# A change to a kernel

A Trainium2 kernel in Tile for eight cores. Each change is traced through the code before it is run; then its result is given, and at the end why.

## The inputs

From the reference program:

~~~python
D_MODEL = 1024
BATCH = 1
SEQ = 512
DEPTH = 2
N_EVEN = (DEPTH + 1) // 2
N_ODD = DEPTH // 2
ATTN_HEADS = 4
QK_DIM = 64
V_DIM = 2 * QK_DIM
ATTN_WIDTH = ATTN_HEADS * V_DIM
Q_BLOCK = 128
LRU_WIDTH = D_MODEL // 2
LRU_HEADS = 4
LRU_HEAD_DIM = LRU_WIDTH // LRU_HEADS
CONV_WIDTH = 4
LRU_C = 8.0
LRU_MIN_RAD = 0.9
LRU_MAX_RAD = 0.999
Q_COLS = ATTN_HEADS * 2 * QK_DIM
K_COLS = ATTN_HEADS * 2 * QK_DIM
V_COLS = ATTN_WIDTH
IN_COLS = Q_COLS + K_COLS + V_COLS + 2 * LRU_WIDTH
MIX_WIDTH = ATTN_WIDTH + LRU_WIDTH
FOURIER_GROUPS = 4
FOURIER_GROUP_DIM = D_MODEL // FOURIER_GROUPS
D_FF = -(-8 * D_MODEL // (3 * 256)) * 256
EPS = 1e-6
kernel_name = 'hybrid_diffattn_rglru_fnet_encoder'
_drawn_inputs = setup_float32
def setup_float32(seed: int = 0) -> dict:
    key = jax.random.key(0)
    ks = jax.random.split(key, 24)
    f32 = jnp.float32
    D = D_MODEL
    nrm = lambda k, shape, s: jax.random.normal(k, shape, f32) * s
    gain = lambda k, shape: 1.0 + 0.05 * jax.random.normal(k, shape, f32)
    rad2 = jax.random.uniform(ks[20], (N_EVEN, 2, LRU_WIDTH), f32,
                              LRU_MIN_RAD ** 2, LRU_MAX_RAD ** 2)
    a0 = jnp.sqrt(rad2)
    return {
        'x': jax.random.normal(ks[0], (BATCH, SEQ, D), f32),
        'ln_mix_pre': gain(ks[1], (DEPTH, D)),
        'ln_mix_post': gain(ks[2], (DEPTH, D)),
        'ln_ffn_pre': gain(ks[3], (DEPTH, D)),
        'ln_ffn_post': gain(ks[4], (DEPTH, D)),
        'w_in': nrm(ks[5], (N_EVEN, D, IN_COLS), D ** -0.5),
        'w_mix_out': nrm(ks[6], (N_EVEN, MIX_WIDTH, D), MIX_WIDTH ** -0.5),
        'lambda_q1': nrm(ks[7], (N_EVEN, QK_DIM), 0.1),
        'lambda_k1': nrm(ks[8], (N_EVEN, QK_DIM), 0.1),
        'lambda_q2': nrm(ks[9], (N_EVEN, QK_DIM), 0.1),
        'lambda_k2': nrm(ks[10], (N_EVEN, QK_DIM), 0.1),
        'attn_subln': gain(ks[11], (N_EVEN, V_DIM)),
        'conv_w': nrm(ks[12], (N_EVEN, CONV_WIDTH, LRU_WIDTH), CONV_WIDTH ** -0.5),
        'conv_b': nrm(ks[13], (N_EVEN, LRU_WIDTH), 0.01),
        'lru_w_a': nrm(ks[14], (N_EVEN, 2, LRU_HEADS, LRU_HEAD_DIM, LRU_HEAD_DIM), LRU_HEAD_DIM ** -0.5),
        'lru_b_a': nrm(ks[15], (N_EVEN, 2, LRU_WIDTH), 0.01),
        'lru_w_i': nrm(ks[16], (N_EVEN, 2, LRU_HEADS, LRU_HEAD_DIM, LRU_HEAD_DIM), LRU_HEAD_DIM ** -0.5),
        'lru_b_i': nrm(ks[17], (N_EVEN, 2, LRU_WIDTH), 0.01),
        'lru_lambda': jnp.log(a0) - jnp.log1p(-a0),
        'w_fourier_out': nrm(ks[18], (N_ODD, D, D), D ** -0.5),
        'w_ffn_gate': nrm(ks[19], (DEPTH, D, D_FF), D ** -0.5),
        'w_ffn_up': nrm(ks[21], (DEPTH, D, D_FF), D ** -0.5),
        'w_ffn_down': nrm(ks[22], (DEPTH, D_FF, D), D_FF ** -0.5),
    }
def setup_float32(seed=0):
    import zlib
    import numpy as np
    out = dict(_drawn_inputs(seed))
    spreads = {}
    factors = {'lambda_q2': 5.371,
     'lambda_k2': 26.618,
     'lru_b_a': 51.938,
     'lru_b_i': 31.575,
     'lambda_q1': 64.0,
     'lambda_k1': 64.0}
    for name, (base, spread) in spreads.items():
        noise = np.random.default_rng([zlib.crc32(name.encode()), seed]).standard_normal(out[name].shape)
        drawn = base * np.exp(spread * noise) if base else spread * noise
        out[name] = __import__('jax').numpy.asarray(drawn.astype(out[name].dtype))
    for name, factor in factors.items():
        out[name] = (out[name] * factor).astype(out[name].dtype)
    return out
def setup_inputs():
    return {k: jnp.asarray(v).astype(jnp.bfloat16) for k, v in setup_float32(0).items()}
~~~

## The kernel

This version passes the check below.

~~~python
import numpy as np
import ml_dtypes
import concourse.bass as bass
from concourse import mybir
BF = mybir.dt.bfloat16
F32 = mybir.dt.float32
I16 = mybir.dt.int16
ACT = mybir.ActivationFunctionType
OP = mybir.AluOpType
GROUPS = [list(range(8))]
ALL = ("core_a", "core_b", "hbm")
def input_shard_spec():
    return {
        "w_ffn_gate": (None, None, ALL),
        "w_ffn_up": (None, None, ALL),
    }
def _bf(a):
    return np.ascontiguousarray(a).astype(ml_dtypes.bfloat16)
def _tables():
    p = np.arange(128)
    t = {}
    t["c_id"] = _bf(np.eye(128))
    per = np.zeros((8, 128, 131))
    for c in range(8):
        for m in range(128):
            per[c, 64 * (c % 2) + m % 64, m] = 1.0
        per[c, :, 128] = 8.0 * 2.0 ** (-2.0 * (c // 2 + 1))
        per[c, :, 129 + c % 2] = 1.0
    t["c_per"] = _bf(per)
    d = np.arange(256)
    ang = 2 * np.pi * ((d[:, None] * d[None, :]) % 256) / 256.0
    fd = np.zeros((128, 2, 2, 256))
    for c in range(2):
        fd[:, c, 0, :] = np.cos(ang)[128 * c : 128 * c + 128] / 16.0
        fd[:, c, 1, :] = -np.sin(ang)[128 * c : 128 * c + 128] / 16.0
    t["c_fd"] = _bf(fd)
    fs = np.zeros((8, 128, 4, 128))
    for c in range(8):
        s = 64 * c + np.arange(64)
        q = np.arange(4)[None, :]
        tt = 64 * (p[:, None] // 16) + 32 * (q // 2) + 2 * (p[:, None] % 16) + q % 2
        a = 2 * np.pi * ((tt[:, :, None] * s[None, None, :]) % 512) / 512.0
        fs[c, :, :, :64] = np.cos(a) / np.sqrt(512.0)
        fs[c, :, :, 64:] = np.sin(a) / np.sqrt(512.0)
    t["c_fs"] = _bf(fs)
    return t
def kernel(tc, ins, outs):
    nc = tc.nc
    with (
        tc.sbuf_pool(name="const", bufs=1) as cp,
        tc.sbuf_pool(name="wts", bufs=1) as wp,
        tc.sbuf_pool(name="work", bufs=1) as sp,
        tc.psum_pool(name="ps", bufs=1) as pp,
        nc.allow_non_contiguous_dma(reason="small strided parameter loads"),
        nc.allow_low_precision(reason="bf16 activations"),
        tc.manual_schedule(
            engines={
                mybir.EngineType.PE,
                mybir.EngineType.Activation,
                mybir.EngineType.SP,
                mybir.EngineType.DVE,
            }
        ),
    ):
        _emit(tc, nc, ins, outs[0], cp, wp, sp, pp)
def _emit(tc, nc, ins, out, cp, wp, sp, pp):
    act, ve, pe, gp = nc.scalar, nc.vector, nc.tensor, nc.gpsimd
    tab = {k: nc.inline_tensor(v, name=k) for k, v in _tables().items()}
    def bank(k, dt=F32):
        return pp.tile([128, 512] if dt == F32 else [128, 1024], dt, name=f"bk{k}", tag=f"bk{k}")
    def load(o, i):
        return nc.sync.dma_start(out=o, in_=i)
    def sload(o, i):
        return nc.gpsimd.dma_start(out=o, in_=i)
    def table(name):
        act.preload_act_table_set(name)
    def after(later, earlier):
        tc.add_manual_dep(
            later.ins,
            earlier.ins.name,
            mybir.DependencyInfo(mybir.DependencyClass.Sync, mybir.DependencyReason.DATA),
        )
    NLE, EXPS, SILU = "natural_log_exp_and_others", "exp_and_others", "silu_and_others"
    x = ins["x"]
    w_in = ins["w_in"]
    xin = [sp.tile([128, 1024], BF, name=f"xin{i}", tag=f"A{i}") for i in range(4)]
    for i in range(4):
        load(xin[i][:], x[0, 128 * i : 128 * i + 128, :])
    ident = cp.tile([128, 128], BF, name="ident")
    act.dma_start(out=ident[:], in_=tab["c_id"][:, :])
    ident = ident[:]
    rows0 = cp.tile([16, 128], BF, name="rows0")
    act.dma_start(out=rows0[:], in_=ins["ln_mix_pre"][:, :].rearrange("l (c p) -> (l c) p", p=128))
    table(NLE)
    it = sp.tile([128, 896], mybir.dt.int32, name="it", tag="pT")
    gp.iota(it[:], pattern=[[-1, 896]], base=384, channel_multiplier=1)
    wz = cp.tile([128, 512], BF, name="wz")
    ve.memset(wz[:], 0.0)
    rows = cp.tile([8, 128], BF, name="rows")
    rows2 = cp.tile([32, 128], BF, name="rows2")
    ve.memset(rows2[:], 0.0)
    eps = cp.tile([128, 1], F32, name="eps")
    ve.memset(eps[:], 1e-6)
    identf = cp.tile([128, 128], F32, name="identf")
    ones = cp.tile([128, 128], BF, name="ones")
    ve.memset(ones[:], 1.0 / 128.0)
    tiny = cp.tile([128, 1], F32, name="tiny")
    ve.memset(tiny[:], 5.5e-20)
    xr = sp.tile([128, 516], BF, name="xr")
    ve.memset(xr[:], 0.0)
    def warm(n, rhs=None, k=7):
        ps = bank(k)
        for _ in range(n):
            if rhs is None:
                pe.matmul(ps[:], wz[:, 0:128], wz[:], start=True, stop=True)
            else:
                pe.matmul(ps[:, 0 : rhs.shape[-1]], wz[:, 0:128], rhs, start=True, stop=True)
    pid = nc.partition_id()
    head = pid // 2
    par = pid % 2
    def wcol(t, start, n):
        return load(t, w_in[0, :, bass.ds(start, n)].rearrange("(k p) n -> p k n", p=128))
    wxr = wp.tile([128, 8, 128], BF, name="wxr")
    wqk = wp.tile([128, 8, 128], BF, name="wqk")
    wyg = wp.tile([128, 8, 64], BF, name="wyg")
    wv = wp.tile([128, 8, 128], BF, name="wv")
    wcol(wxr[:], head * 128 + 1536, 128)
    wcol(wqk[:, :, 0:64], pid * 64, 64)
    wcol(wqk[:, :, 64:128], pid * 64 + 512, 64)
    wcol(wyg[:], pid * 64 + 2048, 64)
    last_mix = wcol(wv[:], head * 128 + 1024, 128)
    lam4 = cp.tile([128, 4, 64], BF, name="lam4")
    for k, nm in enumerate(("lambda_q1", "lambda_k1", "lambda_q2", "lambda_k2")):
        load(lam4[:, k, :], ins[nm][0:1, :].to_broadcast([128, 64]))
    per = cp.tile([128, 131], BF, name="per")
    sload(rows[0:4, :], ins["conv_w"][0, :, bass.ds(head * 128, 128)])
    for k, nm in ((7, "lru_lambda"), (5, "lru_b_a"), (6, "lru_b_i")):
        sload(
            rows[k : k + 1, :].rearrange("o (d p) -> o d p", d=2),
            ins[nm][0:1, :, bass.ds(pid * 64, 64)],
        )
    sload(rows[4:5, :], ins["conv_b"][0:1, bass.ds(head * 128, 128)])
    sload(per[:], tab["c_per"][bass.ds(pid, 1), :, :].rearrange("o p c -> (o p) c"))
    sel = per[:, 0:128]
    wa = wp.tile([128, 2, 64], BF, name="wa")
    wi = wp.tile([128, 2, 64], BF, name="wi")
    for t, nm in ((wa, "lru_w_a"), (wi, "lru_w_i")):
        src = ins[nm][0, :, :, :, :].rearrange("d h p c -> d (h p) c")
        sload(t[:], src[:, bass.ds(head * 128, 128), bass.ds(par * 64, 64)].rearrange("d p c -> p d c"))
    sload(rows2[0:16, :], ins["ln_ffn_pre"][:, :].rearrange("l (c p) -> (l c) p", p=128))
    sload(rows2[16:17, :], ins["attn_subln"][0:1, :])
    wmo, gpost = {}, {}
    xres = [sp.tile([128, 256], BF, name=f"xres{f}") for f in range(2)]
    for l in range(2):
        for nm in ("ln_mix_post", "ln_ffn_post"):
            gpost[nm, l] = cp.tile([128, 256], BF, name=f"{nm}{l}")
    def load_xres(f, k):
        load(xres[f][32 * k : 32 * k + 32, :], x[0, bass.ds(pid * 64 + 32 * f, 32), 256 * k : 256 * k + 256])
    def load_gpost(nm, l, k):
        load(
            gpost[nm, l][32 * k : 32 * k + 32, :],
            ins[nm][l : l + 1, 256 * k : 256 * k + 256].to_broadcast([32, 256]),
        )
    src = ins["w_mix_out"][0, 512:1024, :].rearrange("(p q) c -> p q c", q=4)
    for q in range(4):
        wmo[4 + q] = wp.tile([128, 1024], BF, name=f"wmo{4 + q}", tag=f"wmo{4 + q}")
        load(wmo[4 + q][:], src[:, q, :])
        load_xres(0, q)
    for h in range(4):
        wmo[h] = wp.tile([128, 1024], BF, name=f"wmo{h}", tag=f"wmo{h}")
        load(wmo[h][:], ins["w_mix_out"][0, 128 * h : 128 * h + 128, :])
        load_xres(1, h)
    wg, wu, wd = {}, {}, {0: {}, 1: {}}
    paced = []
    def pace(ld, dep=None):
        if dep is not None:
            after(ld, dep)
        elif len(paced) >= 4:
            after(ld, paced[-4])
        paced.append(ld)
    def load_gu(l):
        for nm, dct in (("w_ffn_gate", wg), ("w_ffn_up", wu)):
            t = wp.tile([128, 8, 352], BF, name=f"{nm}{l}")
            src = ins[nm][l, :, :].rearrange("(k p) n -> p k n", p=128)
            dct[l] = t
            n = 2 if l == 0 else 4
            for c in range(n):
                cs = slice(8 // n * c, 8 // n * (c + 1))
                ld = load(t[:, cs, :], src[:, cs, :])
                if l == 1:
                    pace(ld)
                elif nm == "w_ffn_gate":
                    for k in range(2):
                        load_gpost("ln_mix_post", 0, 2 * c + k)
    CH = [(t, r) for t in range(3) for r in range(8)]
    def load_down(l, chunks, tag=None, dep=None):
        gated = dep is not None
        for n, (t, r) in enumerate(chunks):
            m = 128 if t < 2 else 96
            tg = tag[n] if tag else f"wd{t}_{r}"
            pool = sp if tg[0] in "AC" else wp
            w = pool.tile([128, 1024], BF, name=f"wd{l}_{t}_{r}", tag=tg)
            ld = load(w[0:m, :], ins["w_ffn_down"][l, 352 * r + 128 * t : 352 * r + 128 * t + m, :])
            if l == 1 or gated:
                pace(ld, dep if n < 3 else None)
            wd[l][t, r] = w
    load_gu(0)
    for n, (nm, l) in enumerate((("ln_ffn_post", 0), ("ln_mix_post", 1), ("ln_ffn_post", 1))):
        for c in range(2):
            load_down(0, CH[2 * n + c : min(5, 2 * n + c + 1)])
            for k in range(2):
                load_gpost(nm, l, 2 * c + k)
    def rsqrt(o, v, scale=1.0, bias=None):
        act.activation(o, v, ACT.Ln, bias=eps[:] if bias is None else bias, scale=scale)
        return act.activation(o, o, ACT.Exp, scale=-0.5)
    hnT = [sp.tile([128, 8, 256], BF, name=f"hnT{h}", tag=f"C{h}") for h in range(2)]
    jka = sp.tile([128, 512], BF, name="jka")
    jkd = sp.tile([128, 512], BF, name="jkd")
    ssq = sp.tile([128, 2, 4], F32, name="ssq")
    r0 = sp.tile([128, 4], F32, name="r0")
    pts = [[bank(2 * h + c, BF) for c in range(2)] for h in range(2)]
    bias = cp.tile([128, 896], F32, name="bias")
    ve.scalar_tensor_tensor(bias[:], it[:], -1.0, it[:], OP.mult, OP.min)
    warm(6)
    def stats(i):
        act.activation(jka[:], xin[i][:, 0:512], ACT.Square, accum_out=ssq[:, 0, i : i + 1])
        ve.tensor_tensor_reduce(
            jkd[:], xin[i][:, 512:1024], xin[i][:, 512:1024], 1.0, 0.0, OP.mult, OP.add, ssq[:, 1, i : i + 1]
        )
    def tpose(i):
        for k in range(8):
            o = 256 * (k % 4) + 128 * (i % 2)
            pe.transpose(pts[i // 2][k // 4][:, o : o + 128], xin[i][:, 128 * k : 128 * k + 128], ident)
    cols0 = cp.tile([128, 16], F32, name="cols0")
    gmix = [cols0[:, 0:8], cols0[:, 8:16]]
    def evac(h):
        for k in range(4):
            act.activation(
                hnT[h][:, k, :], pts[h][0][:, 256 * k : 256 * k + 256], ACT.Copy, scale=gmix[0][:, k : k + 1]
            )
        ve.tensor_tensor(
            hnT[h][:, 4:8, :],
            pts[h][1][:].rearrange("p (k t) -> p k t", k=4),
            gmix[0][:, 4:8].unsqueeze(2).to_broadcast([128, 4, 256]),
            OP.mult,
        )
    stats(0)
    tpose(0)
    pc = bank(7, BF)
    pe.transpose(pc[:, 0:16], rows0[:], ident[0:16, 0:16])
    stats(1)
    ve.tensor_copy(cols0[:], pc[:, 0:16])
    ve.tensor_copy(identf[:], ident)
    tpose(1)
    stats(2)
    evac(0)
    tpose(2)
    tpose(3)
    stats(3)
    ve.tensor_tensor(ssq[:, 0, :], ssq[:, 0, :], ssq[:, 1, :], OP.add)
    rsqrt(r0[:], ssq[:, 0, :], 1.0 / 1024.0)
    evac(1)
    def proj(w, m, ps, h):
        for k in range(8):
            pe.matmul(ps[0:m, 256 * h : 256 * h + 256], w[:, k, :], hnT[h][:, k, :], start=(k == 0), stop=(k == 7))
    ps_xr, ps_qk = bank(4), bank(5)
    proj(wxr, 128, ps_xr, 0)
    ps_b = bank(7)
    for i in range(4):
        pe.matmul(
            ps_b[:, 128 * i : 128 * i + 128],
            r0[:, i : i + 1].to_broadcast([128, 128]),
            identf[:],
            start=True,
            stop=True,
        )
    pc = bank(0, BF)
    pe.transpose(pc[:, 0:8], rows[:], ident[0:8, 0:8])
    proj(wxr, 128, ps_xr, 1)
    proj(wqk, 128, ps_qk, 0)
    rB = sp.tile([128, 512], F32, name="rB", tag="xnA")
    act.activation(rB[:], ps_b[:], ACT.Copy)
    cols = cp.tile([128, 8], F32, name="cols")
    ve.tensor_copy(cols[:], pc[:, 0:8])
    cwf, cbf, lf = cols[:, 0:4], cols[:, 4:5], cols[:, 5:8]
    hb = cp.tile([128, 2], F32, name="hb")
    la = cp.tile([128, 4], F32, name="la")
    ls4 = cp.tile([128, 2], F32, name="ls4")
    ve.tensor_scalar(la[:, 0:1], lf[:, 2:3], 0.0, None, OP.min)
    ve.scalar_tensor_tensor(la[:, 1:2], la[:, 0:1], 2.0, lf[:, 2:3], OP.mult, OP.subtract)
    act.activation(la[:, 1:2], la[:, 1:2], ACT.Exp)
    act.activation(la[:, 1:2], la[:, 1:2], ACT.Ln, bias=1.0)
    table(EXPS)
    diag = cp.tile([128, 4, 128], BF, name="diag")
    ve.tensor_tensor(
        diag[:],
        ident.unsqueeze(1).to_broadcast([128, 4, 128]),
        cwf.unsqueeze(2).to_broadcast([128, 4, 128]),
        OP.mult,
    )
    ve.tensor_tensor(xr[:, 2:514], ps_xr[:], rB[:], OP.mult)
    slope = cp.tile([128, 1], F32, name="slope")
    ve.tensor_copy(slope[:], per[:, 128:129])
    ve.tensor_scalar(bias[:], bias[:], slope[:, 0:1], None, OP.mult)
    ve.tensor_scalar(hb[:], lf[:, 0:2], 0.5, None, OP.mult)
    ve.tensor_sub(ls4[:, 0:1], la[:, 0:1], la[:, 1:2])
    ve.tensor_scalar(ls4[:, 1:2], ls4[:, 0:1], -4.0, None, OP.mult)
    ve.tensor_scalar(ls4[:, 0:1], ls4[:, 0:1], 4.0, None, OP.mult)
    ps_c = bank(6)
    for jj in range(4):
        pe.matmul(ps_c[:], diag[:, jj, :], xr[:, jj : jj + 512], start=(jj == 0), stop=(jj == 3))
    xc = sp.tile([128, 512], BF, name="xc")
    act.activation(xc[:], ps_c[:], ACT.Identity, bias=cbf)
    lt = cp.tile([128, 64], F32, name="lt")
    lv = cp.tile([128, 6], F32, name="lv")
    for k in range(2):
        ve.tensor_tensor_reduce(
            lt[:], lam4[:, 2 * k, :], lam4[:, 2 * k + 1, :], 1.0, 0.0, OP.mult, OP.add, lv[:, k : k + 1]
        )
    act.activation(lv[:, 0:2], lv[:, 0:2], ACT.Exp)
    gp.tensor_tensor(lv[:, 2:3], lv[:, 0:1], lv[:, 1:2], OP.subtract)
    gp.tensor_scalar(lv[:, 2:3], lv[:, 2:3], 0.2, None, OP.add)
    proj(wqk, 128, ps_qk, 1)
    kT = sp.tile([64, 512], BF, name="kT")
    qT = sp.tile([64, 512], BF, name="qT")
    ve.tensor_tensor(kT[:], ps_qk[64:128, :], rB[64:128, :], OP.mult)
    ve.tensor_tensor(qT[:], ps_qk[0:64, :], rB[0:64, :], OP.mult)
    mx = sp.tile([128, 4], F32, name="mx")
    sm = sp.tile([128, 4], F32, name="sm")
    pn, pex, s = {}, {}, {}
    def score(i):
        ps_s = bank(i)
        pe.matmul(ps_s[:], qT[:, 128 * i : 128 * i + 128], kT[:], start=True, stop=True)
        s[i] = sp.tile([128, 512], F32, name=f"s{i}", tag=f"s{i}")
        ve.tensor_tensor_reduce(
            s[i][:], ps_s[:], bias[:, 384 - 128 * i : 896 - 128 * i], 1.0, -3.0e38, OP.add, OP.max, mx[:, i : i + 1]
        )
    def gate(w0, w1, bk):
        ps = bank(bk)
        pe.matmul(ps[0:64, :], w0, xc[:], start=True, stop=True)
        pe.matmul(ps[64:128, :], w1, xc[:, ::-1], start=True, stop=True)
        return ps
    ps_r = gate(wa[:, 0, :], wa[:, 1, :], 4)
    ps_i = gate(wi[:, 0, :], wi[:, 1, :], 7)
    ps_x2 = gate(sel[:, 0:64], sel[:, 64:128], 6)
    tr = sp.tile([128, 512], F32, name="tr")
    ti = sp.tile([128, 512], F32, name="ti")
    av = sp.tile([128, 512], F32, name="av")
    th = sp.tile([128, 512], F32, name="th")
    a2 = sp.tile([128, 512], F32, name="a2")
    y = sp.tile([64, 512], F32, name="y")
    y2 = sp.tile([64, 512], F32, name="y2")
    gl = sp.tile([64, 512], F32, name="gl")
    C = [slice(0, 256), slice(256, 512)]
    act.activation(tr[:], ps_r[:], ACT.Tanh, bias=hb[:, 0:1], scale=0.5)
    act.activation(av[:], tr[:], ACT.Exp, bias=ls4[:, 0:1], scale=ls4[:, 0:1])
    act.activation(th[:], tr[:], ACT.Tanh, bias=ls4[:, 1:2], scale=ls4[:, 1:2])
    act.activation(ti[:], ps_i[:], ACT.Tanh, bias=hb[:, 1:2], scale=0.5)
    for i in range(4):
        score(i)
        if i % 2:
            ve.tensor_scalar(mx[:, i - 1 : i + 1], mx[:, i - 1 : i + 1], -0.125, None, OP.mult)
    ps_yg = bank(5)
    proj(wyg, 64, ps_yg, 0)
    proj(wyg, 64, ps_yg, 1)
    gp.tensor_tensor(a2[:], av[:], av[:], OP.mult)
    ve.tensor_tensor(y[:], ps_yg[0:64, :], rB[0:64, :], OP.mult)
    def softmax_exp(i):
        pex[i] = sp.tile([128, 512], BF, name=f"pe{i}")
        act.activation(
            pex[i][:], s[i][:], ACT.Exp, bias=mx[:, i : i + 1], scale=0.125, accum_out=sm[:, i : i + 1]
        )
    def softmax_norm(i):
        ve.reciprocal(sm[:, i : i + 1], sm[:, i : i + 1])
        pn[i] = sp.tile([128, 512], BF, name=f"pn{i}")
        ve.tensor_scalar(pn[i][:], pex[i][:], sm[:, i : i + 1], None, OP.mult)
    ve.scalar_tensor_tensor(lv[:, 3:4], lv[:, 2:3], -1.0, lv[:, 2:3], OP.mult, OP.max)
    ve.tensor_scalar(lv[:, 3:4], lv[:, 3:4], 1.0, None, OP.max)
    ve.reciprocal(lv[:, 3:4], lv[:, 3:4])
    gp.tensor_tensor(lv[:, 4:5], lv[:, 2:3], per[:, 130:131], OP.mult)
    gp.tensor_tensor(lv[:, 4:5], per[:, 129:130], lv[:, 4:5], OP.subtract)
    gp.tensor_tensor(lv[:, 4:5], lv[:, 4:5], lv[:, 3:4], OP.mult)
    gp.tensor_tensor(lv[:, 5:6], lv[:, 3:4], lv[:, 3:4], OP.mult)
    gp.tensor_scalar(lv[:, 5:6], lv[:, 5:6], 1e-6, None, OP.mult)
    softmax_exp(0)
    softmax_exp(1)
    gp.tensor_scalar(a2[:], a2[:], 1.0, None, OP.add)
    gp.tensor_tensor(th[:], a2[:], th[:], OP.mult)
    softmax_exp(2)
    act.activation(y2[:], y[:], ACT.Square, scale=0.21145920643)
    ps_v = bank(0)
    for i in range(4):
        for k in range(8):
            pe.matmul(
                ps_v[:, 128 * i : 128 * i + 128],
                hnT[i // 2][:, k, 128 * (i % 2) : 128 * (i % 2) + 128],
                wv[:, k, :],
                start=(k == 0),
                stop=(k == 7),
            )
    pc = bank(7, BF)
    pe.transpose(pc[:, 0:32], rows2[:], ident[0:32, 0:32])
    v = sp.tile([128, 4, 128], BF, name="v")
    pT = sp.tile([128, 4, 512], BF, name="pT", tag="pT")
    def p_trans(i):
        pt = bank((1, 2, 3, 4)[i], BF)
        for kc in range(4):
            pe.transpose(pt[:, 128 * kc : 128 * kc + 128], pn[i][:, 128 * kc : 128 * kc + 128], ident)
        return pt
    def p_evac(i, pt):
        ve.tensor_copy(pT[:, :, 128 * i : 128 * i + 128], pt[:, 0:512].rearrange("p (k q) -> p k q", k=4))
    softmax_norm(0)
    pt0 = p_trans(0)
    ve.scalar_tensor_tensor(y2[:], y2[:], 1.0, y[:], OP.add, OP.mult)
    ve.tensor_tensor(
        v[:], ps_v[:].rearrange("p (k q) -> p k q", k=4), r0[:].unsqueeze(2).to_broadcast([128, 4, 128]), OP.mult
    )
    softmax_exp(3)
    act.activation(y2[:], y2[:], ACT.Tanh, scale=0.7978845608028654)
    table(NLE)
    softmax_norm(1)
    pt1 = p_trans(1)
    ve.scalar_tensor_tensor(ti[:], ti[:], 1.0, ps_x2[:], OP.add, OP.mult)
    softmax_norm(2)
    pt2 = p_trans(2)
    p_evac(0, pt0)
    p_evac(1, pt1)
    softmax_norm(3)
    pt3 = p_trans(3)
    gp.tensor_scalar(gl[:], y2[:], 1.0, 0.5, OP.add, OP.mult)
    gp.tensor_tensor(gl[:], gl[:], y[:], OP.mult)
    quad = cp.tile([128, 128], F32, name="quad")
    q32 = cp.tile([128, 32], F32, name="q32")
    gp.tensor_tensor(q32[:], ident[:, 0:32], ident[:, 32:64], OP.add)
    gp.tensor_tensor(q32[:], q32[:], ident[:, 64:96], OP.add)
    gp.tensor_tensor(q32[:], q32[:], ident[:, 96:128], OP.add)
    gp.tensor_scalar(
        quad[:].rearrange("p (k m) -> p k m", k=4),
        q32[:].unsqueeze(1).to_broadcast([128, 4, 32]),
        1.0 / 1024.0,
        None,
        OP.mult,
    )
    sq = sp.tile([128, 512], F32, name="sq", tag="a2")
    hh = sp.tile([128, 512], F32, name="hh", tag="tr")
    for n, c in enumerate(C):
        act.activation(sq[:, c], th[:, c], ACT.Ln, scale=0.25, bias=tiny[:])
        act.activation(sq[:, c], sq[:, c], ACT.Exp, scale=0.5)
    ps_o = bank(5)
    def o_mm(i):
        q = slice(128 * i, 128 * i + 128)
        for kc in range(4):
            pe.matmul(ps_o[:, q], v[:, kc, :], pT[:, kc, q], start=(kc == 0), stop=(kc == 3))
    o_mm(0)
    o_mm(1)
    for i, pt in ((2, pt2), (3, pt3)):
        act.activation(
            pT[:, :, 128 * i : 128 * i + 128], pt[:, 0:512].rearrange("p (k q) -> p k q", k=4), ACT.Copy
        )
        o_mm(i)
    for n, c in enumerate(C):
        gp.tensor_tensor(sq[:, c], sq[:, c], ti[:, c], OP.mult)
        ve.tensor_tensor_scan(
            hh[:, c], av[:, c], sq[:, c], 0.0 if n == 0 else hh[:, 255:256], OP.mult, OP.add
        )
    hs_ = sp.tile([64, 512], F32, name="hs_", tag="ti")
    rsend = sp.tile([64, 8, 64], BF, name="rsend")
    rsf = rsend[:].rearrange("p s f -> p (s f)")
    back = hh[64:128, ::-1]
    for eng, c in ((gp, slice(288, 512)), (ve, slice(0, 288))):
        ve.tensor_tensor(hs_[:, c], hh[0:64, c], back[:, c], OP.add)
        sent = eng.tensor_tensor(rsf[:, c], hs_[:, c], gl[:, c], OP.mult)
    cols2 = cp.tile([128, 32], F32, name="cols2")
    ve.tensor_copy(cols2[:], pc[:, 0:32])
    gffn = [cols2[:, 0:8], cols2[:, 8:16]]
    sg = cp.tile([128, 1], F32, name="sg")
    ve.tensor_scalar(sg[:], cols2[:, 16:17], 0.8, None, OP.mult)
    osend = sp.tile([128, 8, 64], BF, name="osend")
    act.activation(osend[:].rearrange("p s f -> p (s f)"), ps_o[:], ACT.Copy, scale=lv[:, 4:5])
    orecv = sp.tile([128, 8, 64], BF, name="orecv")
    rrecv = sp.tile([128, 4, 64], BF, name="rrecv")
    def exchange(items):
        with tc.collective(replica_groups=GROUPS, shared_outs=[o for o, _, _ in items], sems=len(items)) as cc:
            sems = list(cc.sems)
            for (o, i, kw), rs in zip(items, sems):
                inc = cc.remote_dma_broadcast_einops(o, i, remote_sem=rs, **kw)
                cc.wait_inc(rs, inc, acquire=[o])
    exchange(
        [
            (orecv[:], osend[:], dict(rearrange="R p S f -> S p R f")),
            (rrecv[:], rsend[:], dict(rearrange="R (p q) S f -> S (R p) q f", sizes={"q": 4})),
        ]
    )
    load_down(0, CH[5:14], dep=sent)
    warm(4, k=2)
    ps_0 = bank(1)
    s2 = []
    for f in range(2):
        S0 = sp.tile([128, 1], F32, name=f"S0{f}")
        act.activation(jka[:, 0:256], xres[f][:], ACT.Square, accum_out=S0[:])
        pe.matmul(ps_0[:, f : f + 1], quad[:], S0[:], start=True, stop=True)
        s2.append(sp.tile([128, 1], F32, name=f"s2_in{f}"))
    warm(2, k=2)
    def coltile(ps, lhsT, w, first, last):
        for k in range(4):
            i = pe.matmul(
                ps[32 * k : 32 * k + 32, 0:256], lhsT, w[:, 256 * k : 256 * k + 256], start=first, stop=last
            )
        return i
    ps_m = [bank(6), bank(7)]
    od = sp.tile([128, 4, 64], F32, name="od")
    ov = orecv[:].rearrange("p (h m) f -> p h m f", m=2)
    ve.tensor_tensor(od[:], ov[:, :, 0, :], ov[:, :, 1, :], OP.add)
    osq = sp.tile([128, 256], BF, name="osq")
    act.activation(osq[:], od[:].rearrange("p h f -> p (h f)"), ACT.Square)
    ps_n = bank(3)
    pe.matmul(ps_n[:, 0:256], ones[:], osq[:], start=True, stop=True)
    for k in range(4):
        coltile(ps_m[0], rrecv[:, k, 0:32], wmo[4 + k], k == 0, False)
    orr = sp.tile([128, 256], F32, name="orr")
    rsqrt(orr[:], ps_n[:, 0:256], bias=lv[:, 5:6])
    on = sp.tile([128, 256], BF, name="on")
    ve.scalar_tensor_tensor(on[:], od[:].rearrange("p h f -> p (h f)"), sg[:], orr[:], OP.mult, OP.mult)
    for f in range(2):
        ve.tensor_scalar(s2[f][:], ps_0[:, f : f + 1], 1e-6, None, OP.add)
    for k in range(4):
        i = coltile(ps_m[1], rrecv[:, k, 32:64], wmo[4 + k], k == 0, False)
    for f in range(2):
        for k in range(4):
            coltile(ps_m[f], on[:, 64 * k + 32 * f : 64 * k + 32 * f + 32], wmo[k], False, k == 3)
    class Row:
        def __init__(self, f, ps, g, xold, s2, name, last=False):
            self.f, self.ps, self.g, self.xold, self.s2, self.last = f, ps, g, xold, s2, last
            self.name = f"{name}{f}"
            self.S = sp.tile([128, 4], F32, name="S_" + self.name)
            self.sc = sp.tile([128, 8], F32, name="sc_" + self.name)
            self.r1 = self.sc[:, 0:1]
        def sums(self):
            self.scaled()
            self.products()
        def scaled(self):
            S, f = self.S, self.f
            self.w = w = sp.tile([128, 256], F32, name="w_" + self.name, tag=f"s{2 + f}")
            sq = (jka[:, 0:256], self.ps[:, 0:256], ACT.Square)
            if self.last:
                act.activation(*sq, accum_out=S[:, 0:1])
            ve.tensor_tensor(w[:], self.ps[:, 0:256], self.g[:], OP.mult)
            if not self.last:
                act.activation(*sq, accum_out=S[:, 0:1])
        def products(self):
            S, w = self.S, self.w
            if not self.last:
                for k, (o, m) in enumerate(((self.xold, 2.0), (w, 1.0))):
                    ve.tensor_tensor_reduce(
                        jkd[:, 0:256], w[:], o[:], m, 0.0, OP.mult, OP.add, S[:, 2 + k : 3 + k]
                    )
        def means(self):
            psr, self.psq = bank(2 + 2 * self.f), bank(3 + 2 * self.f)
            pe.matmul(psr[:, 0:1], quad[:], self.S[:, 0:1], start=True, stop=True)
            if not self.last:
                pe.matmul(self.psq[:, 0:2], quad[:], self.S[:, 2:4], start=True, stop=True)
            rsqrt(self.r1, psr[:, 0:1])
        def update(self):
            sc, r1, s2 = self.sc, self.r1, self.s2
            ve.tensor_copy(sc[:, 4:5], self.psq[:, 0:1])
            ve.scalar_tensor_tensor(sc[:, 1:2], self.psq[:, 1:2], r1, sc[:, 4:5], OP.mult, OP.add)
            rsqrt(sc[:, 3:4], sc[:, 1:2], scale=r1, bias=s2)
            self.x = sp.tile([128, 256], F32, name="xn_" + self.name, tag=f"xn{self.name[0:2]}{self.f}")
            ve.scalar_tensor_tensor(self.x[:], self.w[:], r1, self.xold[:], OP.mult, OP.add)
            ve.scalar_tensor_tensor(sc[:, 2:3], sc[:, 1:2], r1, s2, OP.mult, OP.add)
            self.hn = sp.tile([128, 256], BF, name="hn_" + self.name, tag=f"hn{self.f}")
            self.hn_op = ve.tensor_scalar(self.hn[:], self.x[:], sc[:, 3:4], None, OP.mult)
            self.s2new = sc[:, 2:3]
    def gather_T(row, g, l):
        f = row.f
        items, rcv = [], []
        pt = bank(1 if f == 0 else 5, BF)
        for j in range(2):
            pe.transpose(pt[:, 128 * j : 128 * j + 128], row.hn[:, 128 * j : 128 * j + 128], ident)
        for j in range(2):
            snd = sp.tile([128, 4, 32], BF, name=f"snd{l}{f}{j}", tag=f"snd{f}{j}")
            row.sent = ve.tensor_tensor(
                snd[:],
                pt[:, 128 * j : 128 * j + 128].rearrange("p (k f) -> p k f", k=4),
                g.rearrange("p (k j) -> p j k", j=2)[:, j, :].unsqueeze(2).to_broadcast([128, 4, 32]),
                OP.mult,
            )
            rcv.append(sp.tile([128, 8, 4, 32], BF, name=f"rcv{l}{f}{j}", tag=f"rcv{f}{j}"))
            items.append((rcv[j][:], snd[:], dict(repeat="R p k f -> S p R k f")))
        exchange(items)
        return rcv
    M = (128, 128, 96)
    def gate_up(l, f, rcv, hook):
        W = (wg[l], wu[l])
        P = [(j, k) for j in range(2) for k in range(4)]
        h01 = sp.tile([128, 8, 2, 32], BF, name=f"h01_{l}{f}", tag=f"h01_{f}")
        h2 = sp.tile([128, 8, 32], BF, name=f"h2_{l}{f}", tag=f"h2_{f}")
        g01 = sp.tile([128, 8, 2, 32], BF, name=f"g01_{l}{f}", tag=f"g01_{f}")
        g2 = sp.tile([128, 8, 32], BF, name=f"g2_{l}{f}", tag=f"g2_{f}")
        for t in range(3):
            m = M[t]
            ps = [bank(2 * t), bank(2 * t + 1)]
            def mm(kd, n):
                j, k = P[n]
                return pe.matmul(
                    ps[kd][0:m, 0:256],
                    W[kd][:, 2 * k + j, 128 * t : 128 * t + m],
                    rcv[j][:, :, k, :],
                    start=(n == 0),
                    stop=(n == 7),
                )
            for n in range(4):
                for kd in range(2):
                    i = mm(kd, n)
                hook(t, n, i)
            for kd in range(2):
                for n in range(4, 8):
                    i = mm(kd, n)
            hook(t, 7, i)
            sg_ = sp.tile([128, 256], F32, name=f"sg{l}{t}{f}", tag=("s0", "s1", "th")[t])
            act.activation(sg_[0:m, :], ps[0][0:m, 0:256], ACT.Silu)
            ve.tensor_tensor(
                (h01[:, :, t, :] if t < 2 else h2[0:m, :, :]),
                sg_[0:m, :].rearrange("p (s f) -> p s f", s=8),
                ps[1][0:m, 0:256].rearrange("p (s f) -> p s f", s=8),
                OP.mult,
            )
        a2a = dict(rearrange="R p S f -> S p R f")
        exchange(
            [
                (g01[:].rearrange("p s t f -> p s (t f)"), h01[:].rearrange("p s t f -> p s (t f)"), a2a),
                (g2[0:96, :, :], h2[0:96, :, :], a2a),
            ]
        )
        return [g01[:, :, 0, :], g01[:, :, 1, :], g2[0:96, :, :]]
    def down(l, f, hr, hook=None):
        pd = bank(6 + f)
        for n, (t, r) in enumerate(CH):
            i = coltile(pd, hr[t][:, r, :], wd[l][t, r][0 : M[t], :], n == 0, n == 23)
            if hook:
                hook(n, i)
        return pd
    wf = []
    fs = wp.tile([128, 4, 128], BF, name="fs")
    fd = wp.tile([128, 2, 2, 256], BF, name="fd")
    def loads0(i):
        load_down(0, CH[14:], dep=i)
        pace(load(fs[:], tab["c_fs"][bass.ds(pid, 1), :, :, :].rearrange("o p q c -> (o p) q c")))
        pace(load(fd[:], tab["c_fd"][:, :, :, :]))
        for k in range(8):
            t = wp.tile([128, 1024], BF, name=f"wf{k}", tag=f"wmo{k}")
            pace(load(t[:], ins["w_fourier_out"][0, 128 * k : 128 * k + 128, :]))
            wf.append(t)
        load_gu(1)
    def loads1(i):
        load_down(1, CH[8:], dep=i)
    def block(l, ps, g, xold, s2, name, loads):
        A = Row(0, ps[0], g, xold[0], s2[0], name)
        B = Row(1, ps[1], g, xold[1], s2[1], name)
        A.sums()
        A.means()
        B.scaled()
        warm((6, 7)[l], k=0)
        A.update()
        rA = gather_T(A, gffn[l], l)
        loads(A.sent)
        B.products()
        warm(5, k=0)
        B.means()
        B.update()
        table(SILU)
        rB = []
        def hook(t, n, i):
            if (t, n) == (0, 7):
                rB.extend(gather_T(B, gffn[l], l))
        hA = gate_up(l, 0, rA, hook)
        hB = gate_up(l, 1, rB, lambda t, n, i: None)
        table(NLE)
        pA = down(l, 0, hA)
        return A, B, pA, hB
    def after_ffn(l, A, B, pA, hB, last):
        g = gpost["ln_ffn_post", l]
        C = Row(0, pA, g, A.x, A.s2new, f"f{l}", last)
        C.sums()
        pB = down(l, 1, hB, lambda n, i: C.means() if n == (5 if last else 12) else None)
        return C, Row(1, pB, g, B.x, B.s2new, f"f{l}", last)
    A, B, pA, hB = block(0, ps_m, gpost["ln_mix_post", 0], xres, [s2[0][:], s2[1][:]], "m0", loads0)
    fdg = [sp.tile([128, 4, 2, 256], BF, name=f"fdg{h}", tag=f"C{h}") for h in range(2)]
    for k in range(8):
        ve.tensor_scalar(fdg[k // 4][:, k % 4, :, :], fd[:, k % 2, :, :], gmix[1][:, k : k + 1], None, OP.mult)
    A, B = after_ffn(0, A, B, pA, hB, False)
    def gather_F(row):
        f = row.f
        xg = [sp.tile([128, 2, 2, 256], BF, name=f"xg{f}{j}", tag=f"rcv{f}{j}") for j in range(2)]
        exchange(
            [
                (
                    xg[k // 2][:, k % 2, :, :],
                    row.hn[32 * k : 32 * k + 32, :],
                    dict(repeat="R (p q) c -> S (R p) q c", sizes={"q": 2}),
                )
                for k in range(4)
            ]
        )
        return xg
    ps_p = [bank(k) for k in range(4)]
    pqT = sp.tile([128, 8, 128], BF, name="pqT")
    def seq_mix(f, xg):
        for k in range(4):
            for e in range(2):
                for q in range(2):
                    i = pe.matmul(
                        ps_p[k][:, 128 * e : 128 * e + 128],
                        xg[k // 2][:, k % 2, q, 128 * e : 128 * e + 128],
                        fs[:, 2 * f + q, :],
                        start=(f == e == q == 0),
                        stop=(f == e == q == 1),
                    )
            if f == 1:
                dst = pqT[:, 2 * k : 2 * k + 2, :].rearrange("p k c -> p (k c)")
                if k % 2 == 0:
                    ve.tensor_copy(dst, ps_p[k][:, 0:256])
                else:
                    act.activation(dst, ps_p[k][:, 0:256], ACT.Copy)
        return i
    A.update()
    xgA = gather_F(A)
    B.sums()
    warm(3, k=4)
    B.means()
    warm(3, k=4)
    B.update()
    xgB = gather_F(B)
    i = seq_mix(0, xgA)
    load_down(1, CH[:4], tag=["A0", "A1", "A2", "A3"], dep=i)
    load_down(1, CH[4:8])
    warm(3, k=4)
    seq_mix(1, xgB)
    fT = sp.tile([128, 8, 64], BF, name="fT")
    for hf in range(2):
        psf = bank(4 + hf)
        for kk in range(4):
            k = 4 * hf + kk
            gq, e = k // 2, k % 2
            for n in range(4):
                c, cs = n // 2, n % 2
                pe.matmul(
                    psf[:, 64 * kk : 64 * kk + 64],
                    fdg[gq // 2][:, 2 * (gq % 2) + c, cs, 128 * e : 128 * e + 128],
                    pqT[:, 2 * gq + c, 64 * cs : 64 * cs + 64],
                    start=(n == 0),
                    stop=(n == 3),
                )
        dst = fT[:, 4 * hf : 4 * hf + 4, :].rearrange("p k c -> p (k c)")
        if hf == 0:
            ve.tensor_copy(dst, psf[:, 0:256])
        else:
            act.activation(dst, psf[:, 0:256], ACT.Copy)
    ps_f = [bank(6), bank(7)]
    for f in range(2):
        for k in range(8):
            coltile(ps_f[f], fT[:, k, 32 * f : 32 * f + 32], wf[k], k == 0, k == 7)
    A, B, pA, hB = block(
        1, ps_f, gpost["ln_mix_post", 1], [A.x, B.x], [A.s2new, B.s2new], "m1", loads1
    )
    A, B = after_ffn(1, A, B, pA, hB, True)
    for row in (A, B):
        f = row.f
        if row is B:
            B.sums()
            B.means()
        x4 = sp.tile([128, 256], BF, name=f"x4{f}")
        ve.scalar_tensor_tensor(x4[:], row.w[:], row.r1, row.xold[:], OP.mult, OP.add)
        og = sp.tile([128, 8, 256], BF, name=f"og{f}", tag=f"C{f}")
        K = [slice(32 * k, 32 * k + 32) for k in range(4)]
        exchange([(og[K[k], :, :], x4[K[k], :], dict(repeat="R p c -> S p R c")) for k in range(4)])
        for k in range(4):
            (nc.scalar if row is B and k % 2 == 0 else nc.sync).dma_start(
                out=out[0, :, 256 * k : 256 * k + 256].rearrange("(r h p) c -> p r h c", h=2, p=32)[:, :, f, :],
                in_=og[K[k], :, :],
            )
~~~

## The check

Each version is built for the chip and then run in the instruction-level simulator with its race detector on. The run must end, and the outputs must be finite and agree with the reference within bounds. A version can fail by a data race, a semaphore race, a deadlock, NaN or inf, wrong values, a read of memory that it has not written, or a refusal by the build. The simulator fills memory that was never written with NaN and refuses most reads of bytes that still belong to an earlier tile. Tile gives a tile its slot at its first write; tiles of one tag take their slots in the order in which the code first writes them, while other ready work may be reordered; a deadlock over slots is found when the kernel is built.

## Change 1, to the kernel above

~~~diff
--- before.py
+++ after.py
@@ -170,7 +170,7 @@
         wmo[h] = wp.tile([128, 1024], BF, name=f"wmo{h}", tag=f"wmo{h}")
         load(wmo[h][:], ins["w_mix_out"][0, 128 * h : 128 * h + 128, :])
         load_xres(1, h)
-    wg, wu, wd = {}, {}, {0: {}, 1: {}}
+    wgu, wd = {}, {0: {}, 1: {}}
     paced = []
     def pace(ld, dep=None):
         if dep is not None:
@@ -179,19 +179,20 @@
             after(ld, paced[-4])
         paced.append(ld)
     def load_gu(l):
-        for nm, dct in (("w_ffn_gate", wg), ("w_ffn_up", wu)):
-            t = wp.tile([128, 8, 352], BF, name=f"{nm}{l}")
+        t = wgu[l] = wp.tile([128, 8, 736], BF, name=f"wgu{l}")
+        n = 2 if l == 0 else 4
+        for nm, o in (("w_ffn_gate", 0), ("w_ffn_up", 384)):
             src = ins[nm][l, :, :].rearrange("(k p) n -> p k n", p=128)
-            dct[l] = t
-            n = 2 if l == 0 else 4
             for c in range(n):
                 cs = slice(8 // n * c, 8 // n * (c + 1))
-                ld = load(t[:, cs, :], src[:, cs, :])
+                ld = load(t[:, cs, o : o + 352], src[:, cs, :])
                 if l == 1:
                     pace(ld)
-                elif nm == "w_ffn_gate":
+                elif o == 0:
                     for k in range(2):
                         load_gpost("ln_mix_post", 0, 2 * c + k)
+    def copy_gu(l):
+        gp.tensor_copy(wgu[l][:, :, 352:384], wgu[l][:, :, 704:736])
     CH = [(t, r) for t in range(3) for r in range(8)]
     def load_down(l, chunks, tag=None, dep=None):
         gated = dep is not None
@@ -233,8 +234,12 @@
             pe.transpose(pts[i // 2][k // 4][:, o : o + 128], xin[i][:, 128 * k : 128 * k + 128], ident)
     cols0 = cp.tile([128, 16], F32, name="cols0")
     gmix = [cols0[:, 0:8], cols0[:, 8:16]]
-    def evac(h):
-        for k in range(4):
+    def evac(h, na):
+        if na < 4:
+            ve.tensor_scalar(
+                hnT[h][:, 3, :], pts[h][0][:, 768:1024], gmix[0][:, 3:4], None, OP.mult
+            )
+        for k in range(na):
             act.activation(
                 hnT[h][:, k, :], pts[h][0][:, 256 * k : 256 * k + 256], ACT.Copy, scale=gmix[0][:, k : k + 1]
             )
@@ -253,13 +258,13 @@
     ve.tensor_copy(identf[:], ident)
     tpose(1)
     stats(2)
-    evac(0)
+    evac(0, 4)
     tpose(2)
     tpose(3)
     stats(3)
     ve.tensor_tensor(ssq[:, 0, :], ssq[:, 0, :], ssq[:, 1, :], OP.add)
     rsqrt(r0[:], ssq[:, 0, :], 1.0 / 1024.0)
-    evac(1)
+    evac(1, 3)
     def proj(w, m, ps, h):
         for k in range(8):
             pe.matmul(ps[0:m, 256 * h : 256 * h + 256], w[:, k, :], hnT[h][:, k, :], start=(k == 0), stop=(k == 7))
@@ -492,15 +497,14 @@
         ]
     )
     load_down(0, CH[5:14], dep=sent)
-    warm(4, k=2)
+    copy_gu(0)
+    warm(7, k=2)
     ps_0 = bank(1)
-    s2 = []
+    s2, S0 = [], []
     for f in range(2):
-        S0 = sp.tile([128, 1], F32, name=f"S0{f}")
-        act.activation(jka[:, 0:256], xres[f][:], ACT.Square, accum_out=S0[:])
-        pe.matmul(ps_0[:, f : f + 1], quad[:], S0[:], start=True, stop=True)
+        S0.append(sp.tile([128, 1], F32, name=f"S0{f}"))
+        act.activation(jka[:, 0:256], xres[f][:], ACT.Square, accum_out=S0[f][:])
         s2.append(sp.tile([128, 1], F32, name=f"s2_in{f}"))
-    warm(2, k=2)
     def coltile(ps, lhsT, w, first, last):
         for k in range(4):
             i = pe.matmul(
@@ -517,14 +521,15 @@
     pe.matmul(ps_n[:, 0:256], ones[:], osq[:], start=True, stop=True)
     for k in range(4):
         coltile(ps_m[0], rrecv[:, k, 0:32], wmo[4 + k], k == 0, False)
+    for k in range(4):
+        i = coltile(ps_m[1], rrecv[:, k, 32:64], wmo[4 + k], k == 0, False)
     orr = sp.tile([128, 256], F32, name="orr")
     rsqrt(orr[:], ps_n[:, 0:256], bias=lv[:, 5:6])
     on = sp.tile([128, 256], BF, name="on")
     ve.scalar_tensor_tensor(on[:], od[:].rearrange("p h f -> p (h f)"), sg[:], orr[:], OP.mult, OP.mult)
     for f in range(2):
+        pe.matmul(ps_0[:, f : f + 1], quad[:], S0[f][:], start=True, stop=True)
         ve.tensor_scalar(s2[f][:], ps_0[:, f : f + 1], 1e-6, None, OP.add)
-    for k in range(4):
-        i = coltile(ps_m[1], rrecv[:, k, 32:64], wmo[4 + k], k == 0, False)
     for f in range(2):
         for k in range(4):
             coltile(ps_m[f], on[:, 64 * k + 32 * f : 64 * k + 32 * f + 32], wmo[k], False, k == 3)
@@ -591,40 +596,44 @@
         return rcv
     M = (128, 128, 96)
     def gate_up(l, f, rcv, hook):
-        W = (wg[l], wu[l])
+        W = wgu[l]
         P = [(j, k) for j in range(2) for k in range(4)]
         h01 = sp.tile([128, 8, 2, 32], BF, name=f"h01_{l}{f}", tag=f"h01_{f}")
         h2 = sp.tile([128, 8, 32], BF, name=f"h2_{l}{f}", tag=f"h2_{f}")
         g01 = sp.tile([128, 8, 2, 32], BF, name=f"g01_{l}{f}", tag=f"g01_{f}")
         g2 = sp.tile([128, 8, 32], BF, name=f"g2_{l}{f}", tag=f"g2_{f}")
-        for t in range(3):
-            m = M[t]
+        def mm(ps, n, o, m, first, last):
+            j, k = P[n]
+            return pe.matmul(ps, W[:, 2 * k + j, o : o + m], rcv[j][:, :, k, :], start=first, stop=last)
+        def rows(ap):
+            return ap.rearrange("p (s f) -> p s f", s=8)
+        for t in range(2):
             ps = [bank(2 * t), bank(2 * t + 1)]
-            def mm(kd, n):
-                j, k = P[n]
-                return pe.matmul(
-                    ps[kd][0:m, 0:256],
-                    W[kd][:, 2 * k + j, 128 * t : 128 * t + m],
-                    rcv[j][:, :, k, :],
-                    start=(n == 0),
-                    stop=(n == 7),
-                )
+            O = (128 * t, 384 + 128 * t)
             for n in range(4):
                 for kd in range(2):
-                    i = mm(kd, n)
+                    i = mm(ps[kd][:, 0:256], n, O[kd], 128, n == 0, False)
                 hook(t, n, i)
             for kd in range(2):
                 for n in range(4, 8):
-                    i = mm(kd, n)
+                    i = mm(ps[kd][:, 0:256], n, O[kd], 128, False, n == 7)
             hook(t, 7, i)
-            sg_ = sp.tile([128, 256], F32, name=f"sg{l}{t}{f}", tag=("s0", "s1", "th")[t])
-            act.activation(sg_[0:m, :], ps[0][0:m, 0:256], ACT.Silu)
-            ve.tensor_tensor(
-                (h01[:, :, t, :] if t < 2 else h2[0:m, :, :]),
-                sg_[0:m, :].rearrange("p (s f) -> p s f", s=8),
-                ps[1][0:m, 0:256].rearrange("p (s f) -> p s f", s=8),
-                OP.mult,
-            )
+            sg_ = sp.tile([128, 256], F32, name=f"sg{l}{t}{f}", tag=f"s{t}")
+            act.activation(sg_[:], ps[0][:, 0:256], ACT.Silu)
+            ve.tensor_tensor(h01[:, :, t, :], rows(sg_[:]), rows(ps[1][:, 0:256]), OP.mult)
+        px, py = bank(4), bank(5)
+        for n in range(4):
+            for h in range(2):
+                mm(py[64 * h : 64 * h + 64, 0:256], n + 4 * h, 640, 64, n == 0, n == 3)
+        for n in range(8):
+            mm(px[:, 0:256], n, 256, 128, n == 0, n == 7)
+        up = sp.tile([64, 2, 256], F32, name=f"up{l}{f}", tag="y")
+        act.activation(up[:, 0, :], py[64:128, 0:256], ACT.Copy)
+        ve.tensor_tensor(up[:, 1, :], py[0:64, 0:256], up[:, 0, :], OP.add)
+        sg_ = sp.tile([128, 256], F32, name=f"sg{l}2{f}", tag="th")
+        act.activation(sg_[0:96, :], px[0:96, 0:256], ACT.Silu)
+        ve.tensor_tensor(h2[64:96, :, :], rows(sg_[64:96, :]), rows(px[96:128, 0:256]), OP.mult)
+        ve.tensor_tensor(h2[0:64, :, :], rows(sg_[0:64, :]), rows(up[:, 1, :]), OP.mult)
         a2a = dict(rearrange="R p S f -> S p R f")
         exchange(
             [
@@ -653,6 +662,7 @@
             wf.append(t)
         load_gu(1)
     def loads1(i):
+        copy_gu(1)
         load_down(1, CH[8:], dep=i)
     def block(l, ps, g, xold, s2, name, loads):
         A = Row(0, ps[0], g, xold[0], s2[0], name)
@@ -705,43 +715,31 @@
         return xg
     ps_p = [bank(k) for k in range(4)]
     pqT = sp.tile([128, 8, 128], BF, name="pqT")
-    def seq_mix(f, xg):
-        for k in range(4):
-            for e in range(2):
-                for q in range(2):
-                    i = pe.matmul(
-                        ps_p[k][:, 128 * e : 128 * e + 128],
-                        xg[k // 2][:, k % 2, q, 128 * e : 128 * e + 128],
-                        fs[:, 2 * f + q, :],
-                        start=(f == e == q == 0),
-                        stop=(f == e == q == 1),
-                    )
-            if f == 1:
-                dst = pqT[:, 2 * k : 2 * k + 2, :].rearrange("p k c -> p (k c)")
-                if k % 2 == 0:
-                    ve.tensor_copy(dst, ps_p[k][:, 0:256])
-                else:
-                    act.activation(dst, ps_p[k][:, 0:256], ACT.Copy)
+    fT = sp.tile([128, 8, 64], BF, name="fT")
+    psfs = []
+    def seq_mix(f, xg, k):
+        for e in range(2):
+            for q in range(2):
+                i = pe.matmul(
+                    ps_p[k][:, 128 * e : 128 * e + 128],
+                    xg[k // 2][:, k % 2, q, 128 * e : 128 * e + 128],
+                    fs[:, 2 * f + q, :],
+                    start=(f == e == q == 0),
+                    stop=(f == e == q == 1),
+                )
         return i
-    A.update()
-    xgA = gather_F(A)
-    B.sums()
-    warm(3, k=4)
-    B.means()
-    warm(3, k=4)
-    B.update()
-    xgB = gather_F(B)
-    i = seq_mix(0, xgA)
-    load_down(1, CH[:4], tag=["A0", "A1", "A2", "A3"], dep=i)
-    load_down(1, CH[4:8])
-    warm(3, k=4)
-    seq_mix(1, xgB)
-    fT = sp.tile([128, 8, 64], BF, name="fT")
-    for hf in range(2):
-        psf = bank(4 + hf)
-        for kk in range(4):
-            k = 4 * hf + kk
-            gq, e = k // 2, k % 2
+    def evacuate(k, dst, ps):
+        dst = dst.rearrange("p k c -> p (k c)")
+        if k % 2 == 0:
+            ve.tensor_copy(dst, ps)
+        else:
+            act.activation(dst, ps, ACT.Copy)
+    def chan_mix(gq):
+        if gq % 2 == 0:
+            psfs.append(bank(4 + gq // 2))
+        psf = psfs[-1]
+        for e in range(2):
+            kk = 2 * (gq % 2) + e
             for n in range(4):
                 c, cs = n // 2, n % 2
                 pe.matmul(
@@ -751,11 +749,28 @@
                     start=(n == 0),
                     stop=(n == 3),
                 )
-        dst = fT[:, 4 * hf : 4 * hf + 4, :].rearrange("p k c -> p (k c)")
-        if hf == 0:
-            ve.tensor_copy(dst, psf[:, 0:256])
-        else:
-            act.activation(dst, psf[:, 0:256], ACT.Copy)
+        if gq % 2:
+            evacuate(gq // 2, fT[:, 2 * gq - 2 : 2 * gq + 2, :], psf[:, 0:256])
+    A.update()
+    xgA = gather_F(A)
+    B.sums()
+    warm(3, k=4)
+    B.means()
+    warm(3, k=4)
+    B.update()
+    xgB = gather_F(B)
+    for k in range(4):
+        i = seq_mix(0, xgA, k)
+    load_down(1, CH[:4], tag=["A0", "A1", "A2", "A3"], dep=i)
+    load_down(1, CH[4:8])
+    warm(3, k=4)
+    for k in range(4):
+        seq_mix(1, xgB, k)
+        evacuate(k, pqT[:, 2 * k : 2 * k + 2, :], ps_p[k][:, 0:256])
+        if k >= 2:
+            chan_mix(k - 2)
+    chan_mix(2)
+    chan_mix(3)
     ps_f = [bank(6), bank(7)]
     for f in range(2):
         for k in range(8):
~~~

### Trace

1. Hunks in order.
 - `wg`, `wu` become `wgu[l]`, a `[128, 8, 736]` tile: gate in columns 0..351, up in 384..735.
 - `copy_gu(l)`: Pool copy of columns 704..735 into 352..383.
 - `evac(h, na)`: for `na=3`, DVE takes slice k=3 of `pts[1][0]`.
 - After the first exchange: `copy_gu(0)`, one `warm(7, k=2)`, `S0` kept in a list. The two `quad` matmuls into `ps_0` (bank 1) move after the recurrent halves of both `ps_m`.
 - `gate_up`: t=0,1 as before. t=2 becomes `px` (bank 4) and `py` (bank 5), plus `up` with tag "y".
 - `loads1`: `copy_gu(1)`.
 - Fourier: `seq_mix` per k, `evacuate`, `chan_mix` interleaved on banks 0..5.

2. Column arithmetic. `mm(px..., n, 256, 128, ...)` reads columns 256..383: gate 256..351 on output rows 0..95, then the copied 352..383 on rows 96..127. The copy's source 704..735 is up index 320..351. `py` uses `o=640`, 64 wide: up 256..319. The products are `h2[64:96]` = gate 320..351 times `px[96:128]` = up 320..351, and `h2[0:64]` = gate 256..319 times up 256..319. This equals the old t=2 product for 96 rows. For t=1, `O = (128, 512)` gives gate 128..255 and up 128..255, also right.

3. The K split in `py`. Half h=0 runs n=0..3 (all of j=0), h=1 runs n=4..7 (j=1), with `first` at n==0 and `last` at n==3 in each half. Does the h=1 start wipe h=0's bits? The halves interleave in one bank: h=0 starts, then h=1 starts, then h=0 accumulates. The Trainium skill's PSUM page says that a first matmul clears the bank only on the quadrants its output touches. Rows 0..63 are quadrants 0 and 1, rows 64..127 are 2 and 3, so the groups are independent. Then `up[:, 0, :]` takes rows 64..127, and `up[:, 1, :]` = `py[0:64]` + `up[:, 0, :]` restores the full K sum.

4. Operand legality at t=2. ACT reads `py[64:128]` and writes partitions 0..63, each side starting on a quadrant boundary. `ve.tensor_tensor(h2[64:96...], rows(sg_[64:96, :]), rows(px[96:128, 0:256]))` has one PSUM and one SBUF input, with starts 64 and 96. The two-SBUF-input quadrant hazard does not apply, and neither does the limit of one PSUM tensor per VectorE instruction. 32 partitions from 96 end at 128. The other two DVE products also have one PSUM or no PSUM input, all SBUF inputs starting at 0. `rows` here is a local function that hides the outer tile only inside `gate_up`, which does not use that tile.

5. Who writes 352..383 before the `px` matmul? `copy_gu(0)` is emitted before the first `gate_up`; `copy_gu(1)` sits in `loads1`, called in `block(1)` after `gather_T(A, ...)` and before `gate_up(1, 0, ...)`. Its source comes from `load(t[:, cs, o : o + 352], ...)` with o=384, all chunks emitted earlier (`load_gu(0)` at the top, `load_gu(1)` in `loads0`). Tile tracks these RAW edges. Pool reading and writing SBUF is legal, and source and destination do not overlap.

6. Can the Pool copy deadlock? `copy_gu(1)` waits for `load_gu(1)`, paced behind earlier SP loads: `load_down(0, CH[14:])`, `fs`, `fd`, `wf`. Those wait on layer-0 events (`A.sent` and release of the `wmo` slots). None needs an event after `copy_gu(1)`. `load_down(1, CH[8:])` is issued after `load_gu(1)` on SP. For layer 0, the gate/up loads have no slot predecessor. No cycle forms.

7. `evac(1, 3)`: DVE reads columns 768..1023 of `pts[1][0]` while ACT reads 0..767 of the same bank. Is that a collision? ScalarE and VectorE reads on one bank and quadrant do raise the error if simultaneous. Tile serializes same-bank accesses by two engines within a tensor; `pts[1][0]` is one tensor, so ACT waits for the earlier-emitted DVE instruction. That costs time only. All eight slices of `hnT[1]` are written: 3 by DVE, 0..2 by ACT, 4..7 by DVE. `evac(0, 4)` is unchanged.

8. `ps_0` reorder. PE: `ps_n`, both `coltile` loops, then quad f=0; DVE after `on` reads column 0; PE f=1 waits for that read by bank; DVE reads column 1. `on` needs `orr`, which needs `ps_n`, already earlier on PE. The start at f=1 clears bits, not column 0's data, which has been read. Bank 1's previous tile `pt0` was read by `p_evac(0, pt0)`, and the next is `gather_T` of A, in code order. `S0` tiles have separate names and are written by ACT first. The two `ps_m` accumulations live in banks 6 and 7, so moving one loop changes no group.

9. Bank 5 in `gate_up`. For f=0 the hook at (0, 7) allocates `pt = bank(5, BF)` for row B, written and read before `py` is first written after t=1. `B.psq` was consumed in `B.update`. The hook still fires: `hook(t, 7, i)` with t=0 remains. Banks 4 and 5 are next used by f=1, in the same order as the code writes them.

10. Slot "y": `up` is `[64, 2, 256]` F32, 2048 bytes, equal to `y`. The last read of `y` is the Pool product into `gl`, long before. Later `up` tiles follow the release of earlier ones by DVE. `sg_` tags s0, s1, th are the same as before. `h2` rows 0..95 are covered by two writes, and the exchange reads only `h2[0:96]`.

11. Fourier loop. k=0: mix, DVE copy of pair 0. k=1: ACT copy. k=2: mix, copy, `chan_mix(0)` on bank 4. k=3: mix, copy, `chan_mix(1)`, then evacuation to `fT[:, 0:4]` by DVE. `chan_mix(2)` opens bank 5; `chan_mix(3)` evacuates `fT[:, 4:8]` by ACT. kk = 2·(gq%2)+e covers 0..3 in each bank, matching the old 4·hf+kk. `chan_mix(gq)` reads `pqT` pair gq, already evacuated. Each 64-column group runs n=0..3 whole, so starts do not cut open groups. The `warm(3, k=4)` tile is first written before `psfs[0]`. `i` passed to `load_down` is still the k=3 result.

12. Space. Tiles summed by tag, padded to 32 bytes: const 11648; weights 7680 + 16384 (wmo) + 23552 (wgu) + 49152 (wd) + 3072 = 99840; work 97568. The total is 209056, against about 208 KiB. The growth is 2·11776 − 4·5632 = 1024 bytes, leaving about 3,800. It fits on this count, with a thin margin where allocator padding is not shown.

13. Forecast. No fault was found. The riskiest new access is the `px` matmul's read of columns 352..383, closed by `gp.tensor_copy(wgu[l][:, :, 352:384], wgu[l][:, :, 704:736])` emitted before each layer's `gate_up`. The residual risk is the space margin and the mixed 64/96 partition starts. The version is expected to pass.

Verdict before the run: it passes the check (chance of passing: 87 in 100).

### Result

The version passed the check.

## Why change 1 passed

A near version read memory that it had not written, or went out of bounds:

~~~text
concourse.bass_interp.WorkerFailure: Worker process crashed during simulation: 1 (exit code 1), 2 (exit code 1), 3 (exit code 1), 4 (exit code 1), 5 (exit code 1), 6 (exit code 1), 7 (exit code 1), 8 (exit code 1)
Worker 1 raised RuntimeError: Attempt to read data for psum tensor bk4_1361 (id: 66) accessed memory that's potentially conflicting with
- bk4_1347 (line 70, id: 65)
(The other workers' errors are in this exception's `raised`, and on stderr.)
~~~

From that version to this one:

~~~diff
--- before.py
+++ after.py
@@ -717,4 +717,5 @@
     pqT = sp.tile([128, 8, 128], BF, name="pqT")
     fT = sp.tile([128, 8, 64], BF, name="fT")
+    psfs = []
     def seq_mix(f, xg, k):
         for e in range(2):
@@ -735,5 +736,7 @@
             act.activation(dst, ps, ACT.Copy)
     def chan_mix(gq):
-        psf = bank(4 + gq // 2)
+        if gq % 2 == 0:
+            psfs.append(bank(4 + gq // 2))
+        psf = psfs[-1]
         for e in range(2):
             kk = 2 * (gq % 2) + e
~~~

The place most easily broken is the two-call bank in `chan_mix`. Calls gq=0 and gq=1 each fill 128 columns of bank 4: `kk = 2 * (gq % 2) + e` gives kk 0,1 and then 2,3, at 64 columns each. Only the odd call evacuates, through `psf[:, 0:256]`. That read is legal only if both halves belong to one tile.

The passing version takes a tile only `if gq % 2 == 0`, and `psf = psfs[-1]` hands the same tile to the odd call. Bank 5 works the same way for gq=2 and 3.

The near version ran `psf = bank(4 + gq // 2)` on every call. The odd call then had a fresh tile in the same slot and wrote only columns 128 to 255. Columns 0 to 127 still belonged to the even call's tile. The message fits: a read through `bk4_1361` met `bk4_1347`. It does not name the calls, but the differing lines change only `chan_mix`, and there bank 4 is read only in the call with gq=1, so the two tiles are those of gq=1 and gq=0.

The deciding rule is the check's: most reads of bytes that still belong to an earlier tile are refused, this one of `psf[:, 0:256]` among them. What the near version would give on a chip was not run.

The trace in hindsight. The forecast was right. Step 11 comes nearest to the deciding place: it counts kk 0..3 per bank and follows both evacuations, but treats the bank as the unit and never says that `psf = psfs[-1]` keeps one tile over two calls. Step 13 names the `px` read as riskiest, while the near version broke in `chan_mix`. Step 12 recounts to 209056 bytes of about 208 KiB, about 3,800 left. The pass settles, for the build and simulator, the space margin and the 64/96 partition starts left open in step 13.

To carry over. When a loop over one PSUM tile is split into a function called per part, check that every part writes the same tile object that the final read covers, since a second tile() call on the same tag is a new tile even in the same bank.
